# A change to a kernel

A Trainium2 kernel in raw Bass. Each change is traced through the code before it is run; then its result is given, and at the end why.

## The inputs

From the reference program:

~~~python
D_MODEL = 1024
BATCH = 1
SEQ = 1024
DEPTH = 1
PLE_DIM = 256
D_MIX = D_MODEL
GLA_WIDTH = D_MIX // 2
GDN_WIDTH = D_MIX - GLA_WIDTH
GLA_HEADS = 4
GLA_DV = GLA_WIDTH // GLA_HEADS
GLA_DK = GLA_DV // 2
GLA_GATE_RANK = 16
GLA_GATE_NORM = 16.0
GDN_HEADS = 4
GDN_DK = GDN_WIDTH // GDN_HEADS
GDN_DV = GDN_WIDTH // GDN_HEADS
GDN_QKV = 2 * GDN_HEADS * GDN_DK + GDN_HEADS * GDN_DV
CONV_WIDTH = 4
CHUNK = 64
N_EXPERTS = 32
TOP_K = 4
D_FF = D_MODEL
SWIGLU_LIMIT = 7.0
SWIGLU_ALPHA = 1.702
MOE_BLOCK = 128
EPS = 1e-6
IN_SPLITS = (GLA_HEADS * GLA_DK, GLA_HEADS * GLA_DK, GLA_WIDTH, GLA_WIDTH, GLA_GATE_RANK,
             GDN_QKV, GDN_WIDTH, GDN_HEADS, GDN_HEADS)
D_IN = 2 * GLA_HEADS * GLA_DK + 2 * GLA_WIDTH + GLA_GATE_RANK + GDN_QKV + GDN_WIDTH + 2 * GDN_HEADS
kernel_name = 'hybrid_gla_gdn_moe_ple_block'
_drawn_inputs = setup_inputs
def setup_inputs(seed: int = 0) -> dict:
    key = jax.random.key(seed)
    ks = jax.random.split(key, 24)
    f32 = jnp.float32
    def nrm(k, shape, scale):
        return jax.random.normal(k, shape, f32) * scale
    def gain(k, shape):
        return 1.0 + 0.02 * jax.random.normal(k, shape, f32)
    dt = jnp.exp(jax.random.uniform(ks[9], (DEPTH, GDN_HEADS), f32, math.log(1e-3), math.log(1e-1)))
    return {
        'x': nrm(ks[0], (BATCH, SEQ, D_MODEL), 1.0),
        'p': nrm(ks[1], (DEPTH, BATCH, SEQ, PLE_DIM), 1.0),
        'g_mix': gain(ks[2], (DEPTH, D_MODEL)),
        'w_in': nrm(ks[3], (DEPTH, D_MODEL, D_IN), D_MODEL ** -0.5),
        'w_gla_gate': nrm(ks[4], (DEPTH, GLA_GATE_RANK, GLA_HEADS * GLA_DK), GLA_GATE_RANK ** -0.5),
        'b_gla_gate': nrm(ks[5], (DEPTH, GLA_HEADS * GLA_DK), 0.1),
        'g_gla_out': gain(ks[6], (DEPTH, GLA_DV)),
        'w_conv': nrm(ks[7], (DEPTH, CONV_WIDTH, GDN_QKV), CONV_WIDTH ** -0.5),
        'gdn_a_log': jnp.log(jax.random.uniform(ks[8], (DEPTH, GDN_HEADS), f32, 1.0, 16.0)),
        'gdn_dt_bias': dt + jnp.log(-jnp.expm1(-dt)),
        'g_gdn_out': gain(ks[10], (DEPTH, GDN_DV)),
        'w_out': nrm(ks[11], (DEPTH, D_MIX, D_MODEL), D_MIX ** -0.5),
        'g_moe': gain(ks[12], (DEPTH, D_MODEL)),
        'w_router': nrm(ks[13], (DEPTH, D_MODEL, N_EXPERTS), D_MODEL ** -0.5),
        'b_router': nrm(ks[14], (DEPTH, N_EXPERTS), 0.01),
        'w_gate_up': nrm(ks[15], (DEPTH, N_EXPERTS, D_MODEL, 2 * D_FF), D_MODEL ** -0.5),
        'b_gate_up': nrm(ks[16], (DEPTH, N_EXPERTS, 2 * D_FF), 0.01),
        'w_down': nrm(ks[17], (DEPTH, N_EXPERTS, D_FF, D_MODEL), D_FF ** -0.5),
        'b_down': nrm(ks[18], (DEPTH, N_EXPERTS, D_MODEL), 0.01),
        'g_ple_in': gain(ks[19], (DEPTH, D_MODEL)),
        'w_ple_gate': nrm(ks[20], (DEPTH, D_MODEL, D_MODEL), D_MODEL ** -0.5),
        'w_ple_proj': nrm(ks[21], (DEPTH, PLE_DIM, D_MODEL), PLE_DIM ** -0.5),
        'g_ple_post': gain(ks[22], (DEPTH, D_MODEL)),
        'g_final': gain(ks[23], (D_MODEL,)),
    }
def setup_inputs(seed=0):
    import zlib
    import numpy as np
    out = dict(_drawn_inputs(seed))
    spreads = {}
    factors = {'b_gate_up': 8.0,
     'b_down': 8.0,
     'g_ple_in': 21.683,
     'g_ple_post': 21.101,
     'g_final': 8.476}
    for name, (base, spread) in spreads.items():
        noise = np.random.default_rng([zlib.crc32(name.encode()), seed]).standard_normal(out[name].shape)
        drawn = base * np.exp(spread * noise) if base else spread * noise
        out[name] = jnp.asarray(drawn.astype(out[name].dtype))
    for name, factor in factors.items():
        out[name] = (out[name] * factor).astype(out[name].dtype)
    return out
~~~

## The kernel

This version passes the check below. Parts that the changes do not touch are left out, as marked.

~~~python
from contextlib import ExitStack, contextmanager
import numpy as np
import concourse.bass as bass
from concourse import mybir
F32 = mybir.dt.float32
F32R = mybir.dt.float32r
BF16 = mybir.dt.bfloat16
I32 = mybir.dt.int32
U32 = mybir.dt.uint32
ALU = mybir.AluOpType
ACT = mybir.ActivationFunctionType
AX = mybir.AxisListType
P = 128
T, D = 1024, 1024
NT, KT = T // P, D // P
C = 64
NC = T // C
NH = 4
GK = 64
# ... lines 20 to 22 left out
HALF = 512
C_GQK, C_GV, C_GR, C_GLR, C_QKV, C_DZ, C_DAB = 0, 512, 1024, 1536, 1552, 3088, 3600
NQKV = 12
# ... lines 26 to 31 left out
LEVELS = 6
K_ID, K_TRI, K_CHUNK, K_HALF, K_STRICT, K_ONES, K_LEVEL = 0, 128, 256, 384, 640, 768, 896
# ... lines 34 to 65 left out
    def sem(name):
        sems.append(nc.alloc_semaphore(name=f"{stage}_{name}"))
        return sems[-1]
# ... lines 69 to 71 left out
def project(nc, g, sem):
# ... lines 73 to 76 left out
    BANKS, RING_W = 4, 3
# ... lines 78 to 80 left out
    with ExitStack() as ph:
        def sb(name, shape, dt=F32):
            return ph.enter_context(nc.sbuf_tensor(name, shape, dt))
        n_hi, n_lo = sb("n_hi", [P, KT, T], F32R), sb("n_lo", [P, KT, T], F32R)
        w = sb("w_in_pieces", [P, 2, D])
        w_hi, w_lo = sb("w_in_hi", [P, RING_W, D], F32R), sb("w_in_lo", [P, RING_W, D], F32R)
        work = sb("project_work", [P, 6, T + 4])
# ... lines 88 to 90 left out
        ps = ph.enter_context(nc.psum_tensor("project_psum", [P, 8, HALF], F32))
# ... lines 92 to 102 left out
        ident = g.k[:, K_ID:K_ID + P]
# ... lines 104 to 107 left out
        acc = [work[:, 2 + i, 0:T] for i in range(2)]
        sg = work[:, 4, 0:T]
        sq = [work[:, 5, 0:T], work[:, 4, 0:T]]
        rt = [work[:, 2, 0:T], work[:, 3, 0:T]]
        rows = [work[:, i, 0:HALF] for i in range(2)]
# ... lines 113 to 142 left out
        def _(pool):
            for n, u in enumerate(BACK):
                i, h = UNITS[u]
                kind, j = KINDS[i]
                if kind == "gv":
# ... lines 148 to 152 left out
                with nc.allow_non_contiguous_dma(reason="the 128 columns of one head"):
                    pool.dma_start(dst.rearrange("(t p) d -> p t d", p=P)[:, 4 * h:4 * h + 4, j * P:(j + 1) * P],
                                   rows[n % 2].rearrange("p (t c) -> p t c", t=4)).then_inc(rows_out[n % 2], 16)
# ... lines 156 to 158 left out
        def _(pe):
# ... lines 160 to 169 left out
            def unit(u):
                i, h = UNITS[u]
                bank, cols = 2 + u % BANKS, slice(h * HALF, (h + 1) * HALF)
# ... lines 173 to 176 left out
                mm = split_product(pe, ps[:, bank, :], lambda k: w_hi[:, i % RING_W, k * P:(k + 1) * P], lambda k: w_lo[:, i % RING_W, k * P:(k + 1) * P],
                                   lambda k: n_hi[:, k, cols], lambda k: n_lo[:, k, cols], KT)
                mm.then_inc(unit_done, 1)
            def turn_dab():
                pe.wait_ge(emptied, last_unit[4] + 1)
                for t in range(NT):
                    mm = pe.transpose(ps[:, 7, 8 * t:8 * t + 8], g.glrT[32:40, t * P:(t + 1) * P], g.k[32:40, K_ID + 32:K_ID + 40])
# ... lines 184 to 204 left out
            pe.transpose(ps[:, 2, 0:R_END], par_rows[:], g.k[0:R_END, K_ID:K_ID + R_END]).then_inc(par_turned, 1)
# ... lines 206 to 222 left out
        def _(act):
# ... lines 224 to 264 left out
            def keep_back(n):
# ... lines 266 to 268 left out
                if n < 2 * NH:
                    if n >= 2:
                        act.wait_ge(rows_out[n % 2], 16 * (n // 2))
                    act.copy(rows[n % 2], ps[:, 6 + n % 2, :]).then_inc(gv_kept, 1)
# ... lines 273 to 277 left out
            for u, (i, h) in enumerate(UNITS):
# ... lines 279 to 281 left out
                cols = slice(h * HALF, (h + 1) * HALF)
                if kind == "gqk":
                    act.activation(g.gqkT[:, j, cols], src, ACT.Copy,
                                   scale=GK ** -0.5 if j < 2 else 1.0).then_inc(emptied, 1)
                elif kind == "small":
                    act.copy(g.glrT[:, cols], src[0:40, :]).then_inc(emptied, 1)
# ... lines 288 to 321 left out
        def _(dve):
            dve.memset(g.eps[:], EPS).then_inc(g.setup_done, 1)
            def keep_lo(t):
                for q in range(2):
                    ks, cols = slice(4 * q, 4 * q + 4), slice(t * P, (t + 1) * P)
                    dve.wait_ge(n_hi_done, 2 * t + q + 1)
                    dve.tensor_tensor(n_lo[:, ks, cols], ps[:, q, :].rearrange("p (k c) -> p k c", k=4), n_hi[:, ks, cols].bitcast(F32),
                                      ALU.subtract).then_inc(norm_ready, 1)
            def split(i):
                dve.wait_ge(w_hi_done, i + 1)
                dve.tensor_tensor(w_lo[:, i % RING_W], w[:, i % 2], w_hi[:, i % RING_W].bitcast(F32), ALU.subtract).then_inc(w_lo_done, 1)
# ... lines 333 to 355 left out
            for j in range(NQKV):
                for tap in range(TAPS):
                    col = g.par[:, R_CONV + tap * NQKV + j:R_CONV + tap * NQKV + j + 1]
                    seen = raw[j % 2][:, tap:tap + T]
# ... lines 360 to 375 left out
            def gate_product(m):
# ... lines 377 to 379 left out
                dve.tensor_tensor(rows[n % 2], ps[:, 6 + n % 2, :], gsig[n % 2], ALU.mult).then_inc(gate_kept, 1)
# ... lines 381 to 391 left out
def w_in_pieces(w_in):
    small = np.zeros((D, P), np.float32)
    small[:, 0:16], small[:, 32:40] = w_in[0, :, C_GLR:C_GLR + 16], w_in[0, :, C_DAB:C_DAB + 8]
    cols = [w_in[0, :, C_GQK:C_GQK + HALF], small, w_in[0, :, C_QKV:C_QKV + NQKV * P], w_in[0, :, C_GV:C_GV + HALF],
            w_in[0, :, C_GR:C_GR + HALF], w_in[0, :, C_DZ:C_DZ + HALF]]
    return np.ascontiguousarray(np.concatenate(cols, axis=1).reshape(KT, P, -1, P).transpose(2, 1, 0, 3).reshape(-1, P, D))
def gla(nc, g, sem):
    STEPS = [("diag", p) for p in range(2)] + [(l, p) for l in range(LEVELS) for p in range(2)]
    with ExitStack() as ph:
        def sb(name, shape, dt=F32):
# ... lines 402 to 408 stand in the diff
        qe = sb("gla_q_decayed", [P, NH, T])
        kdn = sb("gla_k_decayed", [P, NT, 2 * P])
        S = sb("gla_states", [P, 2, NC, P])
        dec = sb("gla_chunk_decay", [P, 2, NC])
        stat = sb("gla_stat", [P, 2, NT, NH])
        gate = sb("gla_gate_in", [P, 2, HALF])
        on = sb("gla_out_normed", [P, 2, HALF])
        one = sb("gla_one", [P, 1])
# ... lines 417 to 431 stand in the diff
            sp.dma_start(g.gv[:], g.gv_dram.rearrange("(t p) d -> p t d", p=P)).then_inc(gv_in, 16)
            for t in range(NT):
                if t >= 2:
                    sp.wait_ge(normed, NH * (t - 1))
                sp.dma_start(gate[:, t % 2, :], g.gates_dram[0].rearrange("(t p) d -> t p d", p=P)[t]).then_inc(gate_in[t % 2], 16)
        @block.gpsimd
        def _(pool):
# ... lines 439 to 450 stand in the diff
            for p in range(2):
                for h in range(2):
                    pe.matmul(ps[:, 4 + 2 * p + h, :], w_gate[:, p * P:(p + 1) * P], g.glrT[0:16, h * HALF:(h + 1) * HALF],
                              start=True, stop=True).then_inc(pre, 1)
            for n, (level, p) in enumerate(STEPS):
                if n == 1:
                    pe.wait_ge(logs, 2)
                    pe.wait_ge(low, 2)
# ... lines 459 to 478 stand in the diff
                mm.then_inc(k_turned, 1)
            for c in range(NC - 1):
                t, r = c // 2, c % 2
                rows = slice(C * r, C * (r + 1))
                if c == 0:
                    pe.wait_ge(k_natural, 4)
                    pe.wait_ge(gv_in, 16)
                if c >= 4:
                    pe.wait_ge(state_done, 2 * (c - 3))
                for h in range(NH):
                    p, e = h // 2, h % 2
                    mm = pe.matmul(ps[GK * e:GK * (e + 1), c % 4, p * P:(p + 1) * P], kdn[rows, t, p * P + GK * e:p * P + GK * (e + 1)],
                                   g.gv[rows, t, h * P:(h + 1) * P], start=True, stop=True)
# ... lines 492 to 497 left out
                    mm = pe.transpose(ps[:, 6 + t % 2, h * P:(h + 1) * P], on[:, t % 2, h * P:(h + 1) * P], ident)
                mm.then_inc(o_turned, 1)
            for t in range(NT):
                if t >= 1:
                    pe.wait_ge(state_done, 2 * min(2 * t + 1, NC - 1))
                else:
                    pe.wait_ge(state_done, 2)
                    pe.wait_ge(qe_done, 4)
                if t >= 2:
# ... lines 507 to 515 stand in the diff
                if t >= 1:
                    turn_out(t - 1)
            turn_out(NT - 1)
        @block.scalar
        def _(act):
            act.wait_ge(prep, 1)
            for p in range(2):
                act.wait_ge(pre, 2 * p + 2)
                src = ps[:, 4 + 2 * p:6 + 2 * p, :].rearrange("p a c -> p (a c)")
                act.activation(dist[:, p, :], src, ACT.Abs, bias=g.par[:, R_BG + p:R_BG + p + 1]).then_inc(act_pre, 1)
                act.wait_ge(act_pre, 3 * p + 1)
                act.activation(dist[:, p, :], dist[:, p, :], ACT.Exp, scale=-1.0).then_inc(act_pre, 1)
                act.wait_ge(act_pre, 3 * p + 2)
# ... lines 529 to 538 stand in the diff
                act.activation(dist[:, p, :], b[:, p, :], ACT.Exp, scale=1.0 / 16).then_inc(chunk_exp, 1)
            act.activation(dec[:], b[:].rearrange("p a (c i) -> p a c i", i=C)[:, :, :, C - 1], ACT.Exp, scale=1.0 / 16).then_inc(chunk_exp, 1)
            for p in range(2):
                act.wait_ge(last_dist, p + 1)
                act.activation(Q[:, p, :], Q[:, p, :], ACT.Exp, scale=1.0 / 16).then_inc(chunk_exp, 1)
            for t in range(NT):
                act.wait_ge(out_done, t + 1)
                for h in range(NH):
                    act.activation(dist[:, 0, h * P:(h + 1) * P], ps[:, 4 + t % 2, h * P:(h + 1) * P], ACT.Square,
                                   accum_out=stat[:, 0, t, h:h + 1]).then_inc(squares, 1)
                act.wait_ge(squares, NH * (t + 1))
                act.activation(stat[:, 1, t, :], stat[:, 0, t, :], ACT.Sqrt, scale=1.0 / P, bias=g.eps[:, 0:1]).then_inc(roots, 1)
                if t >= 1:
                    act.wait_ge(o_turned, t)
                    act.activation(g.mixA[:, :, (t - 1) * P:t * P], ps[:, 6 + (t - 1) % 2, :].rearrange("p (h c) -> p h c", h=NH),
                                   ACT.Copy, scale=g.par[:, R_GLA:R_GLA + 1]).then_inc(o_kept, 1)
            act.wait_ge(o_turned, NT)
            act.activation(g.mixA[:, :, (NT - 1) * P:T], ps[:, 6 + (NT - 1) % 2, :].rearrange("p (h c) -> p h c", h=NH),
                           ACT.Copy, scale=g.par[:, R_GLA:R_GLA + 1]).then_inc(o_kept, 1)
        @block.vector
        def _(dve):
            reset = K[:, 0, :]
            dve.memset(one[:], 1.0).then_inc(prep, 1)
            dve.memset(reset, 1.0).then_inc(prep, 1)
            dve.wait_ge(prep, 2)
            dve.memset(reset.rearrange("p (c i) -> p c i", i=C)[:, :, 0:1], 0.0).then_inc(prep, 1)
            for p in range(2):
                dve.wait_ge(act_pre, 3 * p + 3)
                src = ps[:, 4 + 2 * p:6 + 2 * p, :].rearrange("p a c -> p (a c)")
                dve.tensor_scalar(Q[:, p, :], src, g.par[:, R_BG + p:R_BG + p + 1], 0.0, ALU.add, ALU.min).then_inc(low, 1)
                dve.wait_ge(low, p + 1)
                dve.tensor_tensor(Q[:, p, :], Q[:, p, :], dist[:, p, :], ALU.subtract).then_inc(logs, 1)
                dve.wait_ge(logs, p + 1)
# ... lines 572 to 613 stand in the diff
                dve.wait_ge(chunk_exp, p + 1)
                for e in range(2):
                    rows = slice(GK * e, GK * (e + 1))
                    dve.tensor_tensor(qe[rows, 2 * p + e, :], g.gqkT[rows, p, :], dist[rows, p, :], ALU.mult).then_inc(qe_done, 1)
                dve.wait_ge(chunk_exp, 4 + p)
                dve.tensor_tensor(K[:, p, :], g.gqkT[:, 2 + p, :], Q[:, p, :], ALU.mult).then_inc(kd_done, 1)
            for q in range(4):
                p, half = q // 2, q % 2
                dve.wait_ge(k_turned, q + 1)
                dve.tensor_copy(kdn[:, 4 * half:4 * half + 4, p * P:(p + 1) * P], ps[:, q, :].rearrange("p (t c) -> p t c", t=4)).then_inc(k_natural, 1)
            for c in range(NC - 1):
# ... lines 625 to 630 left out
            for t in range(NT):
# ... lines 632 to 637 left out
                for h in range(NH):
                    cols = slice(h * P, (h + 1) * P)
                    dve.scalar_tensor_tensor(out=on[:, t % 2, cols], in0=ps[:, 4 + t % 2, cols], scalar=stat[:, 1, t, h:h + 1],
                                             in1=gate[:, t % 2, cols], op0=ALU.mult, op1=ALU.mult).then_inc(normed, 1)
def delta(nc, g, sem):
    with ExitStack() as ph:
        def sb(name, shape, dt=F32):
            return ph.enter_context(nc.sbuf_tensor("dn_" + name, shape, dt))
# ... lines 646 to 654 left out
        S = sb("state", [P, 2, G])
# ... lines 656 to 659 left out
        ps = ph.enter_context(nc.psum_tensor("dn_psum", [P, 8, HALF], F32))
        wT, u = E_, LT
        Y, GN, BETA, BN, EBN, KDS, BKE, SP, AB = range(9)
        ident, tri = g.k[:, K_ID:K_ID + P], g.k[:, K_TRI:K_TRI + P]
        def heads(ap):
            return ap.rearrange("p (h c) -> p h c", h=NH)
        def over(ap):
            return ap.unsqueeze(2).to_broadcast([P, NH, P])
# ... lines 668 to 670 left out
        scaled, rows_done, kq_done, kv_turned = sem("scaled_triangles"), sem("rows"), sem("kk_qk"), sem("kv_turned")
# ... lines 672 to 674 left out
        cut, x_done, x_kept, z_done, z_used, t_done, t_kept = (sem(n) for n in (
            "cut", "x_done", "x_kept", "z_done", "z_used", "inv_turned", "inv_kept"))
# ... lines 677 to 682 left out
        STEPS = [(l, t) for l in range(1, LEVELS) for t in range(NT)]
# ... lines 684 to 695 left out
        def _(pool):
            pool.memset(S[:, 0, :], 0.0).then_inc(s_zero, 1)
            for t in range(NT):
                pool.wait_ge(prod, 3 * t + 1)
                pool.tensor_tensor(heads(aqk[:, t, :]), heads(aqk[:, t, :]), tri.unsqueeze(1).to_broadcast([P, NH, P]), ALU.mult).then_inc(masked, 1)
# ... lines 701 to 703 left out
                pool.tensor_tensor(heads(tmp[:, 5, :]), heads(LT[:, t, :]), g.k[:, K_LEVEL:K_LEVEL + P].unsqueeze(1).to_broadcast([P, NH, P]),
                                   ALU.mult).then_inc(cut0, 1)
                pool.wait_ge(cut0, t + 1)
                pool.tensor_tensor(heads(inv_T[:, t, :]), ident.unsqueeze(1).to_broadcast([P, NH, P]), heads(tmp[:, 5, :]),
                                   ALU.subtract).then_inc(inv0, 1)
            for s, (l, t) in enumerate(STEPS):
# ... lines 710 to 714 left out
                mask = g.k[:, K_LEVEL + l * P:K_LEVEL + (l + 1) * P]
                pool.tensor_tensor(heads(tmp[:, s % 2, :]), heads(LT[:, t, :]), mask.unsqueeze(1).to_broadcast([P, NH, P]), ALU.mult).then_inc(cut, 1)
            for c in range(NC - 1):
# ... lines 718 to 724 left out
        def _(pe):
            def mm4(bank, lhs, rhs, **kw):
                for h in range(NH):
                    mm = pe.matmul(ps[:, bank, h * P:(h + 1) * P], lhs(h), rhs(h), start=True, stop=True)
# ... lines 729 to 734 left out
            for t in range(NT):
                cols = slice(t * P, (t + 1) * P)
# ... lines 737 to 745 left out
                mm4(KK, lambda h: g.qkvT[:, NH + h, cols], lambda h: g.qkvT[:, NH + h, cols]).then_inc(kq_done, 1)
                mm4(QK, lambda h: g.qkvT[:, NH + h, cols], lambda h: g.qkvT[:, h, cols]).then_inc(kq_done, 1)
# ... lines 748 to 750 left out
                for bank, at in ((KN, NH), (VN, 2 * NH)):
                    for h in range(NH):
                        mm = pe.transpose(ps[:, bank, h * P:(h + 1) * P], g.qkvT[:, at + h, cols], ident)
# ... lines 754 to 763 left out
            N = len(STEPS)
            for s in range(N + 2):
                if s < N:
                    l, t = STEPS[s]
                    pe.wait_ge(cut, s + 1)
# ... lines 769 to 775 left out
                if 1 <= s <= N:
                    q = s - 1
                    l, t = STEPS[q]
# ... lines 779 to 782 left out
                if s >= 2 and STEPS[s - 2][0] < LEVELS - 1:
                    q = s - 2
                    l, t = STEPS[q]
# ... lines 786 to 791 left out
            for t in range(NT):
                cols = slice(t * P, (t + 1) * P)
# ... lines 794 to 801 left out
                mm4(6 + t % 2, lambda h: part(inv_T[:, t, :], h), lambda h: g.qkvT[:, 2 * NH + h, cols]).then_inc(sol_done, 1)
# ... lines 803 to 809 left out
            for c in range(NC):
                t, r = c // 2, c % 2
                rows = slice(C * r, C * (r + 1))
                cols = slice(t * P + C * r, t * P + C * (r + 1))
# ... lines 814 to 823 left out
                for h in range(NH):
                    mm = pe.matmul(ps[rows, c % 2, h * P:(h + 1) * P], wT[:, t, h * P + C * r:h * P + C * (r + 1)], part(state, h),
# ... lines 826 to 829 left out
                for h in range(NH):
                    mm = pe.matmul(ps[rows, 4 + t % 2, h * P:(h + 1) * P], g.qkvT[:, h, cols], part(state, h),
                                   start=(h == 0), stop=False, skip_group_check=True)
                pe.wait_ge(delta_done, c + 1)
                if c < NC - 1:
                    if c >= 2:
                        pe.wait_ge(s_done, c - 1)
                    for h in range(NH):
                        mm = pe.matmul(ps[:, 2 + c % 2, h * P:(h + 1) * P], g.qkvT[rows, NH + h, t * P:(t + 1) * P],
                                       tmp[rows, t % 2, h * P:(h + 1) * P], start=True, stop=True)
# ... lines 840 to 842 left out
                if r == 1:
                    pe.wait_ge(masked, NT)
                    for h in range(NH):
                        mm = pe.matmul(ps[:, 4 + t % 2, h * P:(h + 1) * P], part(aqk[:, t, :], h), part(tmp[:, t % 2, :], h),
                                       start=False, stop=(h == NH - 1), skip_group_check=True)
# ... lines 848 to 851 left out
        def _(act):
# ... lines 853 to 855 left out
            act.activation(small[:, AB], small[:, Y], ACT.Abs).then_inc(soft, 1)
            act.wait_ge(soft, 2)
            act.activation(small[:, AB], small[:, AB], ACT.Exp, scale=-1.0).then_inc(soft, 1)
            act.wait_ge(soft, 3)
            act.activation(small[:, AB], small[:, AB], ACT.Ln, bias=one[:, 0:1]).then_inc(soft, 1)
            act.activation(par[:, 0, :], par[:, 0, :], ACT.Exp).then_inc(soft, 1)
            act.wait_ge(small_ready, 2)
            act.activation(small[:, EBN], small[:, BN], ACT.Exp).then_inc(small_exp, 1)
            act.activation(small[:, KDS], small[:, KDS], ACT.Exp).then_inc(small_exp, 1)
            act.activation(decS[:].rearrange("p r t h -> p (r t h)"), ps[:, 7, 64:128], ACT.Exp).then_inc(small_exp, 1)
            for t in range(NT):
# ... lines 867 to 869 left out
                act.activation(tmp[:, 2 + t % 2, :], ps[:, ROWS, :], ACT.Exp).then_inc(row_exp, 1)
                act.wait_ge(apart, NH * (t + 1))
                act.activation(E_[:, t, :], E_[:, t, :], ACT.Exp).then_inc(pair_exp, 1)
# ... lines 873 to 875 left out
                for h in range(NH):
                    act.activation(bk[:, t, h * P:(h + 1) * P], ps[:, KN, h * P:(h + 1) * P], ACT.Copy,
                                   scale=small[:, BKE, t, h:h + 1]).then_inc(nat_done, 1)
                    act.activation(g.qkvT[:, NH + h, t * P:(t + 1) * P], ps[:, KN, h * P:(h + 1) * P], ACT.Copy,
                                   scale=small[:, KDS, t, h:h + 1]).then_inc(nat_done, 1)
                act.wait_ge(kv_turned, 2 * t + 2)
                for h in range(NH):
                    act.activation(g.qkvT[:, 2 * NH + h, t * P:(t + 1) * P], ps[:, VN, h * P:(h + 1) * P], ACT.Copy,
                                   scale=small[:, BETA, t, h:h + 1]).then_inc(v_done, 1)
# ... lines 885 to 887 left out
            N = len(STEPS)
            for s in range(N + 2):
# ... lines 890 to 894 left out
                if s >= 2 and STEPS[s - 2][0] < LEVELS - 1:
                    q = s - 2
                    act.wait_ge(t_done, q + 1)
                    act.copy(inv[:, STEPS[q][1], :], ps[:, 4 + q % 2, :]).then_inc(t_kept, 1)
# ... lines 899 to 901 left out
            def keep_out(t):
                act.wait_ge(o_turned, t + 1)
                act.activation(g.mixB[:, :, t * P:(t + 1) * P], heads(ps[:, 6, :]), ACT.Copy, scale=g.par[:, R_GDN:R_GDN + 1]).then_inc(o_kept, 1)
            for t in range(NT):
# ... lines 906 to 910 left out
                act.activation(stat[:, 1, t, :], stat[:, 0, t, :], ACT.Sqrt, scale=1.0 / P, bias=g.eps[:, 0:1]).then_inc(roots, 1)
# ... lines 912 to 915 left out
        def _(dve):
            dve.memset(one[:], 1.0).then_inc(one_set, 1)
            dve.wait_ge(par_in, 32)
            dve.tensor_tensor(small[:, Y], g.dab[:, :, 0:NH], par[:, 1:2, :].to_broadcast([P, NT, NH]), ALU.add).then_inc(y_ready, 1)
# ... lines 920 to 922 left out
            dve.scalar_tensor_tensor(out=small[:, GN], in0=small[:, SP], scalar=-1.0, in1=par[:, 0:1, :].to_broadcast([P, NT, NH]),
# ... lines 924 to 927 left out
            dve.tensor_tensor(small[:, KDS].rearrange("p t h -> p (t h)"), ps[:, 7, 32:64], small[:, BN].rearrange("p t h -> p (t h)"),
                              ALU.subtract).then_inc(small_ready, 1)
# ... lines 930 to 932 left out
            def scale(t):
# ... lines 934 to 939 left out
            for t in range(NT):
                cols = slice(t * P, (t + 1) * P)
                dve.wait_ge(row_exp, t + 1)
                for h in range(NH):
                    dve.tensor_scalar(E_[:, t, h * P:(h + 1) * P], ps[:, ROWS, h * P:(h + 1) * P], small[:, BN, t, h:h + 1], 0.0,
                                      ALU.subtract, ALU.min).then_inc(apart, 1)
# ... lines 946 to 949 left out
                dve.tensor_tensor(g.qkvT[:, 0:NH, cols], g.qkvT[:, 0:NH, cols], heads(tmp[:, 2 + t % 2, :]), ALU.mult).then_inc(qd_done, 1)
# ... lines 951 to 958 left out
            for s, (l, t) in enumerate(STEPS):
# ... lines 960 to 962 left out
                dve.tensor_tensor(inv_T[:, t, :], inv_T[:, t, :], ps[:, 2 + s % 2, :], ALU.subtract).then_inc(z_used, 1)
# ... lines 964 to 966 left out
            def norm_out(t):
# ... lines 968 to 973 left out
                for h in range(NH):
                    cols = slice(h * P, (h + 1) * P)
                    dve.scalar_tensor_tensor(out=tmp[:, NORM_ON[t % 2], cols], in0=ps[:, 4 + t % 2, cols], scalar=stat[:, 1, t, h:h + 1],
                                             in1=tmp[:, NORM_GATE[t % 2], cols], op0=ALU.mult, op1=ALU.mult).then_inc(normed, 1)
            dve.wait_ge(u_kept, NT)
            dve.wait_ge(s_zero, 1)
            for c in range(NC):
                t, r = c // 2, c % 2
                rows = slice(C * r, C * (r + 1))
# ... lines 983 to 985 left out
                dve.tensor_tensor(tmp[rows, t % 2, :], u[rows, t, :], ps[rows, c % 2, :], ALU.subtract).then_inc(delta_done, 1)
# ... lines 987 to 993 left out
def route(nc, g, sem):
    with ExitStack() as ph:
        def sb(name, shape, dt=F32):
            return ph.enter_context(nc.sbuf_tensor("rt_" + name, shape, dt))
# ... lines 998 to 1004 left out
        rows = xnT[:, 0:6]
# ... lines 1006 to 1012 left out
        ps = ph.enter_context(nc.psum_tensor("rt_psum", [P, 8, HALF], F32))
# ... lines 1014 to 1019 left out
        turned, kept, logits, logit_sb, top_done, index_done, index_f, hot_done, chosen_done = (sem(n) for n in (
# ... lines 1021 to 1026 left out
        def _(sp):
# ... lines 1028 to 1034 left out
            sp.dma_start(rows[:, 0:4], g.b_gate_up.rearrange("a e (j c) -> (a e j) c", c=P).rearrange("(q r) c -> r q c", r=P)).then_inc(rows_in, 16)
            sp.dma_start(rows[:, 4:6], g.b_down.rearrange("a e (j c) -> (a e j) c", c=P).rearrange("(q r) c -> r q c", r=P)).then_inc(rows_in, 16)
# ... lines 1037 to 1050 left out
        def _(pe):
# ... lines 1052 to 1067 left out
            def turn_tile(t):
                pe.wait_ge(normed, t + 1)
                if t >= 1:
                    pe.wait_ge(kept, 2 * t)
# ... lines 1072 to 1075 left out
            def router_tile(t):
                pe.wait_ge(kept, 2 * (t + 1))
# ... lines 1078 to 1109 left out
        def _(act):
            def keep_turned(t):
                for q in range(2):
# ... lines 1113 to 1115 left out
                    act.copy(xnT[:, 4 * q:4 * q + 4, :], ps[:, 4 + q, :].rearrange("p (k c) -> p k c", k=4)).then_inc(kept, 1)
            for t in range(NT):
# ... lines 1118 to 1123 left out
                act.activation(stat[:, 1, t:t + 1], stat[:, 0, t:t + 1], ACT.Sqrt, scale=1.0 / D, bias=g.eps[:, 0:1]).then_inc(rooted, 1)
                keep_turned(t)
            for t in range(NT):
                act.wait_ge(neg_done, t + 1)
                act.activation(top[:, t, 0:TOPK], top[:, t, 0:TOPK], ACT.Exp, bias=neg[:, t, 0:1], accum_out=neg[:, t, 1:2]).then_inc(exp_done, 1)
# ... lines 1129 to 1188 left out
class Experts:
    GATE_UP = [(0, 1), (2, 3)]
    DOWN = (4, 5)
    TURN, LIST = 6, 7
    def __init__(self, nc, g, sem, ph):
        self.nc, self.g = nc, g
        def sb(name, shape, dt=F32):
            return ph.enter_context(nc.sbuf_tensor("ex_" + name, shape, dt))
# ... lines 1197 to 1199 left out
        self.step = sb("step", [P, 2, NT, E])
# ... lines 1201 to 1221 left out
        self.ps = ph.enter_context(nc.psum_tensor("ex_psum", [P, 8, HALF], F32))
# ... lines 1223 to 1245 left out
    def dve_find(self, dve, x, e):
        dve.wait_ge(self.list_summed, x)
        dve.tensor_tensor(self.mark[:], self.g.k[:, K_IOTA:K_IOTA + CAP].unsqueeze(1).to_broadcast([P, NT, CAP]),
                          self.g.place[:, :, bass.ds(e, 1)].to_broadcast([P, NT, CAP]), ALU.is_equal).then_inc(self.marked, 1)
# ... lines 1250 to 1252 left out
        for rows, index, n in ((self.rows_a[:], self.list_a, 0), (self.rows_b[0:CAP - P, :], self.list_b, 1)):
# ... lines 1254 to 1270 left out
    def dve_order(self, dve):
        g, step = self.g, self.order_step
# ... lines 1273 to 1281 left out
        dve.memset(self.key[:, 0:1], float(2 * T * E)).then_inc(step, 1)
# ... lines 1283 to 1318 left out
    def dve_slots(self, dve):
# ... lines 1320 to 1335 left out
        dve.tensor_tensor(g.share[:], g.top[:, :, 0:TOPK], g.neg[:, :, 1:2].to_broadcast([P, NT, TOPK]), ALU.mult).then_inc(self.share_done, 1)
# ... lines 1337 to 1361 left out
        for half, bank in ((0, gate_bank), (1, up_bank)):
# ... lines 1363 to 1389 left out
    def act_sigmoid(self, act, m, c):
        act.wait_ge(self.gu_kept, 16 * m + 4 * c + 2 + 8)
        act.wait_ge(self.act_step, 8 * m + 2 * c + 2)
        act.activation(self.sig[:, c % 2], self.gate[:, c % 2], ACT.Sigmoid, scale=1.702).then_inc(self.sig_done, 1)
    def pe_down(self, pe, m, c, width):
        w = ring_slot(self.g, 8 + c).rearrange("p (k n) -> p k n", k=KT)
        bank = self.DOWN[c % 2]
# ... lines 1397 to 1411 left out
    def pe_turn_y(self, pe, fill, kept, q):
        if q == 0:
            pe.wait_ge(self.yT_kept, kept)
# ... lines 1415 to 1433 left out
def experts(nc, g, sem):
    with ExitStack() as ph:
        x = Experts(nc, g, sem, ph)
        block = ph.enter_context(nc.Block())
        def rows(region):
# ... lines 1439 to 1463 left out
        def _(sp):
# ... lines 1465 to 1498 left out
            def fill(r):
                into = g.y_dram[Y_FIRST:, :].rearrange("(r n p) d -> r p n d", r=ROUNDS - 1, p=P)[bass.ds(r - 1, 1)]
                sp.dma_start(into.rearrange("a p n d -> (a p) n d"),
                             x.y_a[:].unsqueeze(1).to_broadcast([P, Y_ROUND // P, D])).then_inc(x.filled, 16)
# ... lines 1503 to 1623 left out
def finish(nc, g, sem):
    AHEAD = 2
    with ExitStack() as ph:
        def sb(name, shape, dt=F32):
            return ph.enter_context(nc.sbuf_tensor("fi_" + name, shape, dt))
        w_gate, w_proj, post, final = g.ple_weights
        w_hi, w_lo = sb("w_gate_hi", [P, KT, D], F32R), sb("w_gate_lo", [P, KT, D], F32R)
        y = [sb("rows", [P, TOPK, D]), g.ring_a[:, 0:2].rearrange("p s (k n) -> p (s k) n", n=D)]
# ... lines 1632 to 1638 left out
        ps = ph.enter_context(nc.psum_tensor("fi_psum", [P, 8, HALF], F32))
# ... lines 1640 to 1677 left out
        def _(pe):
# ... lines 1679 to 1693 left out
            def gate(t):
# ... lines 1695 to 1700 left out
                for half in range(2):
                    if half == 1 and t + 1 < NT:
                        turn(t + 1)
                    cols = slice(half * HALF, (half + 1) * HALF)
# ... lines 1705 to 1723 left out
        def _(act):
            def embed(t):
# ... lines 1726 to 1728 left out
                act.activation(stat[:, 1, t:t + 1], stat[:, 0, t:t + 1], ACT.Sqrt, scale=1.0 / D, bias=g.eps[:, 0:1]).then_inc(pe_root, 1)
# ... lines 1730 to 1842 left out
def program(nc, arrays, out):
# ... lines 1844 to 1859 left out
    with ExitStack() as ctx:
        def sb(name, shape, dt=F32):
            return ctx.enter_context(nc.sbuf_tensor(name, shape, dt))
# ... lines 1863 to 1868 left out
        with ExitStack() as mixed:
            with ExitStack() as mixers:
                g.dab = mixers.enter_context(nc.sbuf_tensor("dab", [P, NT, 8], F32))
                g.qkvT = mixers.enter_context(nc.sbuf_tensor("qkvT", [P, NQKV, T], F32))
                with ExitStack() as gl:
                    g.gqkT = gl.enter_context(nc.sbuf_tensor("gqkT", [P, 4, T], F32))
# ... lines 1875 to 1877 left out
                    g.gv = gl.enter_context(nc.sbuf_tensor("gv", [P, NT, HALF], F32))
# ... lines 1879 to 1923 left out
~~~

## The check

Each version is built for the chip and then run in the instruction-level simulator with its race detector on. The run must end, and the outputs must be finite and agree with the reference within bounds. A version can fail by a data race, a semaphore race, a deadlock, NaN or inf, wrong values, a read of memory that it has not written, or a refusal by the build. The simulator fills memory that was never written with NaN and refuses most reads of bytes that still belong to an earlier tile. The race detector takes semaphore waits and drains, with what follows from them, as order. Queue order serves between TensorE's matmuls and transposes, except in the row-tile case below; on another engine it does not order a compute instruction's write after an earlier compute instruction's read, whatever the distance. It also counts as data races, when nothing orders them, two engines on one PSUM bank and 32-partition quadrant, reads included; two matmuls from different row tiles of one tiling mode into one bank and quadrant; and two Pool instructions in which different Q7 cores both read or both write the same 16 partitions, the cores being counted from each operand's start partition. A wait on an engine's compute instruction covers its earlier compute instructions. Most reads of SBUF or PSUM bytes last written under another tensor's name are refused, padding included.

## Change 1, to the kernel above

~~~diff
--- before.py
+++ after.py
@@ -402,7 +402,8 @@
             return ph.enter_context(nc.sbuf_tensor(name, shape, dt))
         w_gate = sb("w_gla_gate", [16, 2 * P])
         b = sb("gla_b", [P, 2, T])
-        A = sb("gla_scores", [P, NH, NT, P])
+        A = sb("gla_scores", [P, NH, NT, C])
+        cut = sb("gla_level_masks", [P, 1 + LEVELS, C])
         dist = sb("gla_dist", [P, 2, T])
         Q = sb("gla_q_level", [P, 2, T])
         K = sb("gla_k_level", [P, 2, T])
@@ -417,15 +418,23 @@
         ps = ph.enter_context(nc.psum_tensor("gla_psum", [P, 8, HALF], F32))
         wg_in, gv_in, gate_in = sem("w_gate_in"), sem("gv_in"), [sem(f"gate_in{i}") for i in range(2)]
         prep, pre, act_pre, low, logs, run_sum = sem("prepared"), sem("gate_product"), sem("act_softplus"), sem("low"), sem("logs"), sem("running_sum")
-        zeroed, dist_done, decay_done, q_done, k_done = sem("zeroed"), sem("distance"), sem("level_decay"), sem("q_level"), sem("k_level")
+        zeroed, decay_done, q_done, k_done = sem("zeroed"), sem("level_decay"), sem("q_level"), sem("k_level")
+        masks_done, q_dist, k_dist = sem("level_masks"), sem("q_distance"), sem("k_distance")
         score_done, kept = sem("scores"), sem("scores_kept")
         edge_exp, chunk_exp, qe_done, last_dist, kd_done = sem("edge_exp"), sem("chunk_exp"), sem("q_decayed"), sem("last_dist"), sem("k_decayed")
         k_turned, k_natural, added, state_done = sem("k_turned"), sem("k_natural"), sem("state_added"), sem("state_done")
         out_done, squares, roots, inverses, normed, o_turned, o_kept = (sem(n) for n in ("out", "out_squares", "out_roots", "out_inverse", "out_normed", "out_turned", "out_kept"))
         ident = g.k[:, K_ID:K_ID + P]
         block = ph.enter_context(nc.Block())
-        def bank_of(step, half, parity):
-            return 4 * (step % 2) + 2 * half + parity
+        def bank_of(step, parity):
+            return 2 * (step % 4) + parity
+        def halves(ap, level):
+            m = 1 << level
+            v = ap.rearrange("p (a i) -> p a i", i=2 * m)
+            return v[:, :, 0:m], v[:, :, m:2 * m]
+        def middle(level, p):
+            m = 1 << level
+            return b[:, p, :].rearrange("p (a i) -> p a i", i=2 * m)[:, :, m - 1:m].to_broadcast([P, T // (2 * m), m])
         @block.sync
         def _(sp):
             sp.dma_start(w_gate[:], g.w_gla_gate.rearrange("a k n -> (a k) n")).then_inc(wg_in, 16)
@@ -439,12 +448,26 @@
             pool.memset(A[:], 0.0).then_inc(zeroed, 1)
             pool.memset(qe[:], 0.0).then_inc(zeroed, 1)
             pool.memset(S[:, :, 0, :], 0.0).then_inc(zeroed, 1)
+            pool.memset(K[:], 0.0).then_inc(zeroed, 1)
+            def k_distance(n):
+                level, p = STEPS[n]
+                if n >= 4:
+                    pool.wait_ge(q_done, n - 3)
+                    pool.wait_ge(k_done, n - 3)
+                pool.tensor_tensor(halves(dist[:, n % 2, :], level)[0], middle(level, p), halves(b[:, p, :], level)[0], ALU.subtract).then_inc(k_dist, 1)
+            k_distance(2)
+            k_distance(3)
             for n in range(2, len(STEPS)):
                 level, p = STEPS[n]
                 pool.wait_ge(decay_done, n - 1)
                 if n >= 4:
-                    pool.wait_ge(score_done, 4 * (n - 1))
-                pool.tensor_tensor(K[:, n % 2, :], g.gqkT[:, 2 + p, :], dist[:, n % 2, :], ALU.mult).then_inc(k_done, 1)
+                    pool.wait_ge(score_done, 2 * (n - 1))
+                else:
+                    pool.wait_ge(zeroed, 5)
+                pool.tensor_tensor(halves(K[:, n % 2, :], level)[0], halves(g.gqkT[:, 2 + p, :], level)[0], halves(dist[:, n % 2, :], level)[0],
+                                   ALU.mult).then_inc(k_done, 1)
+                if n + 2 < len(STEPS):
+                    k_distance(n + 2)
         @block.tensor
         def _(pe):
             pe.wait_ge(wg_in, 16)
@@ -459,20 +482,20 @@
                 if n >= 2:
                     pe.wait_ge(q_done, n - 1)
                     pe.wait_ge(k_done, n - 1)
-                    pe.wait_ge(kept, 4 * (n - 1))
-                for half in range(2):
-                    for parity in range(2):
-                        rows = slice(GK * parity, GK * (parity + 1))
-                        for i in range(4):
-                            t = 4 * half + i
-                            cols = slice(t * P, (t + 1) * P)
-                            kk, qq = (g.gqkT[rows, 2 + p, cols], g.gqkT[rows, p, cols]) if level == "diag" else (K[rows, n % 2, cols], Q[rows, n % 2, cols])
-                            mm = pe.matmul(ps[:, bank_of(n, half, parity), i * P:(i + 1) * P], kk, qq, start=True, stop=True)
-                        mm.then_inc(score_done, 1)
+                if n >= 4:
+                    pe.wait_ge(kept, 2 * (n - 3))
+                for parity in range(2):
+                    rows = slice(GK * parity, GK * (parity + 1))
+                    for c in range(NC):
+                        t, r = c // 2, c % 2
+                        cols = slice(c * C, (c + 1) * C)
+                        kk, qq = (g.gqkT[rows, 2 + p, cols], g.gqkT[rows, p, cols]) if level == "diag" else (K[rows, n % 2, cols], Q[rows, n % 2, cols])
+                        mm = pe.matmul(ps[C * r:C * (r + 1), bank_of(n, parity), t * C:(t + 1) * C], kk, qq, start=True, stop=True)
+                    mm.then_inc(score_done, 1)
             for q in range(4):
                 p, half = q // 2, q % 2
                 pe.wait_ge(kd_done, p + 1)
-                pe.wait_ge(kept, 4 * len(STEPS))
+                pe.wait_ge(kept, 2 * len(STEPS))
                 for i in range(4):
                     t = 4 * half + i
                     mm = pe.transpose(ps[:, q, i * P:(i + 1) * P], K[:, p, t * P:(t + 1) * P], ident)
@@ -507,9 +530,10 @@
                     pe.wait_ge(normed, NH * (t - 1))
                 bank = 4 + t % 2
                 for h in range(NH):
-                    pe.matmul(ps[:, bank, h * P:(h + 1) * P], A[:, h, t, :], g.gv[:, t, h * P:(h + 1) * P],
-                              start=(h == 0), stop=False, skip_group_check=True)
                     for r in range(2):
+                        rows = slice(C * r, C * (r + 1))
+                        pe.matmul(ps[rows, bank, h * P:(h + 1) * P], A[rows, h, t, :], g.gv[rows, t, h * P:(h + 1) * P],
+                                  start=(h == 0), stop=False, skip_group_check=True)
                         mm = pe.matmul(ps[C * r:C * (r + 1), bank, h * P:(h + 1) * P], qe[:, h, t * P + C * r:t * P + C * (r + 1)],
                                        S[:, h // 2, 2 * t + r, :], start=False, stop=(h == NH - 1), skip_group_check=True)
                 mm.then_inc(out_done, 1)
@@ -529,10 +553,9 @@
                 act.activation(dist[:, p, :], dist[:, p, :], ACT.Ln, bias=one[:, 0:1]).then_inc(act_pre, 1)
                 act.wait_ge(act_pre, 3 * p + 3)
             for n in range(2, len(STEPS)):
-                act.wait_ge(dist_done, n - 1)
-                act.activation(dist[:, n % 2, :], dist[:, n % 2, :], ACT.Abs).then_inc(edge_exp, 1)
-                act.wait_ge(edge_exp, n - 1)
-                act.activation(dist[:, n % 2, :], dist[:, n % 2, :], ACT.Exp, scale=-1.0 / 16).then_inc(decay_done, 1)
+                act.wait_ge(q_dist, n - 1)
+                act.wait_ge(k_dist, n - 1)
+                act.activation(dist[:, n % 2, :], dist[:, n % 2, :], ACT.Exp, scale=1.0 / 16).then_inc(decay_done, 1)
             act.wait_ge(q_done, len(STEPS) - 2)
             act.wait_ge(k_done, len(STEPS) - 2)
             for p in range(2):
@@ -572,42 +595,44 @@
                 dve.wait_ge(prep, 3)
                 dve.tensor_tensor_scan(b[:, p, :], reset, Q[:, p, :], 0.0, ALU.mult, ALU.add).then_inc(run_sum, 1)
             dve.wait_ge(run_sum, 2)
-            dve.wait_ge(zeroed, 3)
-            def distance(n):
+            def q_distance(n):
                 level, p = STEPS[n]
-                m = 1 << level
-                v = b[:, p, :].rearrange("p (a i) -> p a i", i=2 * m)
                 if n >= 4:
                     dve.wait_ge(q_done, n - 3)
                     dve.wait_ge(k_done, n - 3)
-                dve.tensor_tensor(dist[:, n % 2, :].rearrange("p (a i) -> p a i", i=2 * m), v,
-                                  v[:, :, m - 1:m].to_broadcast([P, T // (2 * m), 2 * m]), ALU.subtract).then_inc(dist_done, 1)
+                dve.tensor_tensor(halves(dist[:, n % 2, :], level)[1], halves(b[:, p, :], level)[1], middle(level, p), ALU.subtract).then_inc(q_dist, 1)
             def q_level(n):
                 level, p = STEPS[n]
                 dve.wait_ge(decay_done, n - 1)
                 if n >= 4:
-                    dve.wait_ge(score_done, 4 * (n - 1))
-                dve.tensor_tensor(Q[:, n % 2, :], g.gqkT[:, p, :], dist[:, n % 2, :], ALU.mult).then_inc(q_done, 1)
+                    dve.wait_ge(score_done, 2 * (n - 1))
+                dve.tensor_tensor(halves(Q[:, n % 2, :], level)[1], halves(g.gqkT[:, p, :], level)[1], halves(dist[:, n % 2, :], level)[1],
+                                  ALU.mult).then_inc(q_done, 1)
             def keep(n):
                 level, p = STEPS[n]
-                mask = g.k[:, K_ID:K_ID + P] if level == "diag" else g.k[:, K_LEVEL + level * P:K_LEVEL + (level + 1) * P]
-                for half in range(2):
-                    for parity in range(2):
-                        dve.wait_ge(score_done, 4 * n + 2 * half + parity + 1)
-                        dve.copy_predicated(A[:, 2 * p + parity, 4 * half:4 * half + 4, :],
-                                            mask.bitcast(I32).unsqueeze(1).to_broadcast([P, 4, P]),
-                                            ps[:, bank_of(n, half, parity), :].rearrange("p (t c) -> p t c", t=4)).then_inc(kept, 1)
-            distance(2)
-            distance(3)
+                mask = cut[:, 0 if level == "diag" else 1 + level, :]
+                for parity in range(2):
+                    dve.wait_ge(score_done, 2 * n + parity + 1)
+                    dve.copy_predicated(A[:, 2 * p + parity], mask.bitcast(I32).unsqueeze(1).to_broadcast([P, NT, C]),
+                                        ps[:, bank_of(n, parity), :].rearrange("p (t c) -> p t c", t=NT)).then_inc(kept, 1)
+            q_distance(2)
+            q_distance(3)
+            for r in range(2):
+                rows, cols = slice(C * r, C * (r + 1)), slice(C * r, C * (r + 1))
+                dve.tensor_copy(cut[rows, 0, :], g.k[rows, K_ID:K_ID + P][:, cols]).then_inc(masks_done, 1)
+                dve.tensor_copy(cut[rows, 1:, :], g.k[rows, K_LEVEL:K_LEVEL + LEVELS * P].rearrange("p (l c) -> p l c", c=P)[:, :, cols]).then_inc(masks_done, 1)
+            dve.memset(Q[:], 0.0).then_inc(zeroed, 1)
+            dve.wait_ge(masks_done, 4)
+            dve.wait_ge(zeroed, 5)
             for n in range(len(STEPS)):
                 keep(n)
                 if n + 2 < len(STEPS):
                     q_level(n + 2)
                 if n + 4 < len(STEPS):
-                    distance(n + 4)
+                    q_distance(n + 4)
             for p in range(2):
                 v = b[:, p, :].rearrange("p (a i) -> p a i", i=C)
-                dve.wait_ge(score_done, 4 * len(STEPS))
+                dve.wait_ge(score_done, 2 * len(STEPS))
                 dve.tensor_tensor(Q[:, p, :].rearrange("p (a i) -> p a i", i=C), v[:, :, C - 1:C].to_broadcast([P, NC, C]), v,
                                   ALU.subtract).then_inc(last_dist, 1)
             for p in range(2):
~~~

### Trace

1. Hunks in order.
   - A shrinks to [P, NH, NT, C]; new `cut` is [P, 7, 64].
   - Semaphore `dist_done` goes; `masks_done`, `q_dist`, `k_dist` come. `bank_of` becomes 2*(n%4)+parity. Helpers `halves` and `middle` appear.
   - Pool: a fourth memset, of all of K, on `zeroed`; `k_distance` on b and dist; a half-width K product.
   - PE scores: 64x64 blocks into two banks per step; `kept` and `score_done` counts halve.
   - PE output: one A matmul per 64-row half.
   - ACT: Abs goes; Exp with +1/16 after both distance semaphores.
   - DVE: `zeroed, 3` wait goes; half-width distance and Q; `cut` copies; a memset of Q on `zeroed`; `keep` per parity; final `score_done` count.

2. Space. A falls from 4·8·128·4 = 16384 to 8192 bytes per partition. `cut` adds 7·64·4 = 1792. The total shrinks, so there is room.

3. `bank_of`. Steps 0, 1, 2, 3 use banks (0,1), (2,3), (4,5), (6,7); step 4 returns to (0,1). The gate products sit in banks 4 to 7. Could step 2 overwrite them early? At n == 1 PE already runs `pe.wait_ge(logs, 2)` and `pe.wait_ge(low, 2)`, which cover the ACT Abs and DVE reads of those banks. At n = 4, `pe.wait_ge(kept, 2 * (n - 3))` is 2, both copies of step 0; at n = 13 it is 20, steps 0 to 9. The reuse is ordered.

4. Pool, the fourth memset. `pool.memset(K[:], 0.0)` writes K[:, 0, :] and K[:, 1, :], with no wait on Pool in front of it: the hunk begins right after `def _(pool):` and shows only the memsets of A, qe and S before it. Is anything else using K that early? DVE has `reset = K[:, 0, :]`. It runs `dve.memset(reset, 1.0)`, then zeroes every 64th column, then reads it in `dve.tensor_tensor_scan(b[:, p, :], reset, Q[:, p, :], ...)` for p = 0 and 1.

5. What could order the two? DVE waits `prep`, `act_pre`, `low` and `logs` up to the scans; none is raised by Pool. DVE's first printed wait on `zeroed` is the 5 that follows the Q memset, after both scans. In the other direction Pool waits neither `prep` nor `run_sum` before its memset. So Pool's write of K[:, 0, :] and DVE's writes and scan reads of it are unordered on every schedule. The Trainium skill's overview says the engines run in parallel and synchronise only through semaphores. This is a data race on SBUF. If the memset lands before a scan, the reset row is all zero and the running sum is lost.

6. Next on Pool: `k_distance(2)`. For n = 2 the `n >= 4` branch is skipped, so no wait occurs. It reads b[:, 0, :] through `middle` and `halves` and writes dist[:, 0, :], level 0. b is written by the DVE scan, whose completion is `run_sum`; only DVE waits `run_sum, 2`. Previously Pool touched b and dist only after `decay_done`. Nothing now orders this read after the scan: a second race, and possibly a read of b before its first write. The write also meets ACT's Abs, Exp and Ln on dist[:, 0, :] and DVE's `ALU.subtract` reading it. `k_distance(3)` does the same with p = 1 and dist[:, 1, :].

7. Later `k_distance` trips. At loop n = 2 it calls n = 4, waiting `q_done, 1` and `k_done, 1`; those are the consumers of dist[:, 0, :] at step 2. At n = 13's call from loop n = 11 the waits are 10, which covers step 11. These trips are ordered.

8. `zeroed`. Pool raises 4 and DVE 1; Pool at n = 2, 3 and DVE both wait 5, the full sum, so no partial mix can satisfy these waits. DVE raises its own before waiting, and Pool's four precede its wait. Could this cycle? ACT's step 2 needs `q_dist` 1 and `k_dist` 1, both issued before those waits. No cycle.

9. ACT. `q_dist` and `k_dist` at n-1 cover both halves, and Exp with +1/16 sees nonpositive arguments, since b falls inside a chunk (log gates are at most zero): b_mid − b_j for the first half and b_i − b_mid for the second. Removing Abs is sound arithmetically.

10. Stale halves of Q and K. At a new level the untouched half keeps older products or zeros. The level mask in `cut` selects only pairs of key in the first half and query in the second, both freshly written. The Q memset follows `run_sum, 2`, so the scans have read Q first. These hold.

11. `cut`: four copies, each raising `masks_done`, then `dve.wait_ge(masks_done, 4)` before `keep(0)`. Rows 64 to 127 take columns 64 to 127, the matching diagonal block. Every byte of `cut` is written before it is read.

12. PE tiles. Score parity selects the row tile, and each parity has its own bank; r selects different quadrants. In the output, A's row tile r writes only partitions C·r onward, so the two row tiles use different quadrants. `start=(h == 0)` for each r clears its own two quadrants before the qe matmul adds, and later heads find clear bits on their columns. The accumulation is right.

13. Counts: 14 steps give 28 `kept` and 28 `score_done`, matching `2 * len(STEPS)`. `score_done, 2 * (n - 1)` covers step n-2. Correct.

14. Weighing. The K memset against the reset row is unordered on any timing and comes earlier in Pool's stream than `k_distance(2)`, whose unordered read of b could also surface as an unwritten or foreign read. The forecast is a data race first, with that read as the alternative symptom.

Verdict before the run: it fails with a data race (chance of passing: 2 in 100).

### Result

The version failed with a data race.

~~~text
RaceCondition: Single-core race (core 0)
WRITE(gla_k_level) without proper synchronization with prior op WRITE(gla_k_level) which is DVE instruction #167, but this WRITE is only synchronized with DVE instructions through #165.
Prior Instruction I-3895 : DVE Memset out=[dt.float32@gla_k_level_set:[[2048, 128], [1, 1024]]] mode=Const constant=1065353216  update:S[gla_prepared]++1
Current Instruction I-2912 :  PL Memset out=[dt.float32@gla_k_level_set:[[2048, 128], [1, 2048]]] mode=Const constant=0  update:S[gla_zeroed]++1
~~~

## Trying a fix

Steps 4 and 5 found this: I-2912 is Pool's `pool.memset(K[:], 0.0)`, and I-3895, DVE #167, is `dve.memset(reset, 1.0)`; Pool is synchronized only through #165. Pool must wait for both scans, which also orders `k_distance(2)` and `k_distance(3)` from step 6.

~~~diff
--- before.py
+++ after.py
@@ -449,4 +449,5 @@
             pool.memset(qe[:], 0.0).then_inc(zeroed, 1)
             pool.memset(S[:, :, 0, :], 0.0).then_inc(zeroed, 1)
+            pool.wait_ge(run_sum, 2)
             pool.memset(K[:], 0.0).then_inc(zeroed, 1)
             def k_distance(n):
~~~

`run_sum` at 2 puts the K memset after both reads of `reset`, and both early `k_distance` calls after the scans of `b` and the softplus work on `dist`. The scans need nothing from Pool in the printed lines, so no cycle arises, and `zeroed` still totals 5. The remaining risks are an unprinted wait and a race check that treats the interleaved halves of `dist` as overlapping; both look small. Chance of passing: 88 in 100.

The patched version passed the check.

The pass confirms that `run_sum` at 2 orders the K memset after the uses of `reset`, and it shows no deadlock; the patched version was not run on a chip. This cures the fault and keeps the whole change. Most of the overlap that it removes was the fault itself; it also holds back until the second scan the clear of K[:, 1, :], which `reset` does not use, and `k_distance(2)`, which needs only the first scan. No run tested separately that those two calls need the wait.

## Why change 1 failed

The deciding rule is in the Trainium skill's architecture overview: engines run in parallel and synchronise only through semaphores, and unsynchronised access to one memory is a real hazard.

In the kernel before the change, Pool first wrote K after `pool.wait_ge(decay_done, n - 1)`. That followed ACT's work on the distances, which DVE issues after `dve.wait_ge(run_sum, 2)`. A run of the failing version on the chip could go wrong: zeros landing between the reset setup and a scan destroy the running sum (not run).

The trace in hindsight. Steps 4 and 5 decided it.

Step 5 is false in "If the memset lands before a scan, the reset row is all zero": landing before `dve.memset(reset, 1.0)` is harmless, because DVE then rewrites the row. The harm needs it to land after that setup has begun.

Step 6's second fault, `k_distance(2)` and `k_distance(3)` reading b unordered with the scans, is absent from the patched version, since both follow `pool.wait_ge(run_sum, 2)`. The failing run stopped earlier, so no run shows it alone. Step 6 is false in "Previously Pool touched b and dist only after `decay_done`" as far as b goes: in the printed lines before the change Pool read dist after that wait and did not touch b.

Step 10's claim about which pairs the level mask selects rests on mask contents that are left out; the patched version's values support it. Its pass also supports, in the simulator, the bank, count and accumulation readings of steps 3, 8, 12 and 13.

To carry over. When a change adds or moves a write to another engine, look for every other use of those bytes, under an alias too, such as `reset` in K, and for semaphore order, direct or through other engines, between the write and each of them.
